# A change to a kernel

A Trainium2 kernel in raw Bass. Each change is traced through the code before it is run; then its result is given, and at the end why.

## The inputs

From the reference program:

~~~python
D_MODEL = 1024
BATCH = 1
SEQ = 1024
DEPTH = 1
DEC_BATCH = 8
DEC_SEQ = 4
PAST_LEN = 8192
PAGE_SIZE = 128
D_CONV = D_MODEL // 2
D_POOL = D_MODEL - D_CONV
D_MIX = D_CONV + D_POOL
CONV_WIDTH = 31
CONV_CTX = CONV_WIDTH - 1
CONV_HEADS = 8
POOL_WINDOWS = (2, 4, 8, 16)
N_POOL_GROUPS = len(POOL_WINDOWS)
POOL_GROUP = D_POOL // N_POOL_GROUPS
POOL_CTX = max(POOL_WINDOWS) - 1
N_MEM = 256
X_HEADS = 4
X_HEAD_DIM = D_MODEL // X_HEADS
D_FF = 4 * D_MODEL
LN_EPS = 1e-5
DN_ALPHA = (2.0 * DEPTH) ** 0.25
DN_BETA = (8.0 * DEPTH) ** -0.25
kernel_name = "hybrid_conv_pool_xattn_decoder_step"
_drawn_inputs = setup_inputs
def setup_inputs(seed: int = 0) -> dict:
    key = jax.random.key(seed)
    ks = iter(jax.random.split(key, 40))
    nrm = lambda shape, scale: jax.random.normal(next(ks), shape, jnp.float32) * scale
    d_in = 2 * D_CONV + D_POOL
    return {
        "x_prompt": nrm((BATCH, SEQ, D_MODEL), 1.0),
        "x_sample": nrm((DEC_BATCH, DEC_SEQ, D_MODEL), 1.0),
        "mem_prompt": nrm((BATCH, N_MEM, D_MODEL), 1.0),
        "cache_mem_k": nrm((DEPTH, DEC_BATCH, N_MEM, X_HEADS, X_HEAD_DIM), 1.0),
        "cache_mem_v": nrm((DEPTH, DEC_BATCH, N_MEM, X_HEADS, X_HEAD_DIM), DN_BETA),
        "state_conv": nrm((DEPTH, DEC_BATCH, CONV_CTX, D_CONV), 0.5),
        "state_pool": nrm((DEPTH, DEC_BATCH, POOL_CTX, D_POOL), 1.0),
        "w_in": nrm((DEPTH, D_MODEL, d_in), D_MODEL ** -0.5),
        "b_in": nrm((DEPTH, d_in), 0.02),
        "conv_w": nrm((DEPTH, CONV_WIDTH, D_CONV), CONV_WIDTH ** -0.5),
        "conv_b": nrm((DEPTH, D_CONV), 0.02),
        "gn_g": 1.0 + nrm((DEPTH, D_CONV), 0.02),
        "gn_b": nrm((DEPTH, D_CONV), 0.02),
        "pool_w": nrm((DEPTH, N_POOL_GROUPS, POOL_GROUP, POOL_GROUP), POOL_GROUP ** -0.5),
        "pool_scale": 1.0 + nrm((DEPTH, D_POOL), 0.1),
        "w_out": nrm((DEPTH, D_MIX, D_MODEL), D_MIX ** -0.5 * DN_BETA),
        "ln1_g": 1.0 + nrm((DEPTH, D_MODEL), 0.02),
        "ln1_b": nrm((DEPTH, D_MODEL), 0.02),
        "xq_w": nrm((DEPTH, D_MODEL, D_MODEL), D_MODEL ** -0.5),
        "xk_w": nrm((DEPTH, D_MODEL, D_MODEL), D_MODEL ** -0.5),
        "xv_w": nrm((DEPTH, D_MODEL, D_MODEL), D_MODEL ** -0.5 * DN_BETA),
        "xo_w": nrm((DEPTH, D_MODEL, D_MODEL), D_MODEL ** -0.5 * DN_BETA),
        "ln2_g": 1.0 + nrm((DEPTH, D_MODEL), 0.02),
        "ln2_b": nrm((DEPTH, D_MODEL), 0.02),
        "w1": nrm((DEPTH, D_MODEL, D_FF), D_MODEL ** -0.5),
        "b1": nrm((DEPTH, D_FF), 0.02),
        "w2": nrm((DEPTH, D_FF, D_MODEL), D_FF ** -0.5 * DN_BETA),
        "b2": nrm((DEPTH, D_MODEL), 0.02),
        "ln3_g": 1.0 + nrm((DEPTH, D_MODEL), 0.02),
        "ln3_b": nrm((DEPTH, D_MODEL), 0.02),
    }
def setup_inputs(seed=0):
    import zlib
    import numpy as np
    out = dict(_drawn_inputs(seed))
    spreads = {}
    factors = {'b_in': 2.689,
     'conv_b': 6.293,
     'gn_g': 21.4,
     'gn_b': 22.128,
     'ln1_g': 2.729,
     'ln1_b': 2.741,
     'ln2_g': 2.706,
     'ln2_b': 2.747,
     'b1': 4.62,
     'b2': 18.826,
     'ln3_g': 7.581,
     'ln3_b': 8.015,
     'pool_scale': 3.84}
    for name, (base, spread) in spreads.items():
        noise = np.random.default_rng([zlib.crc32(name.encode()), seed]).standard_normal(out[name].shape)
        drawn = base * np.exp(spread * noise) if base else spread * noise
        out[name] = __import__('jax').numpy.asarray(drawn.astype(out[name].dtype))
    for name, factor in factors.items():
        out[name] = (out[name] * factor).astype(out[name].dtype)
    return out
~~~

## The kernel

This version passes the check below. Parts that the changes do not touch are left out, as marked.

~~~python
from contextlib import ExitStack
import concourse.bass as bass
from concourse import mybir
P = 128
D = 1024
NB = D // P
TP = 1024
SB, ST = 8, 4
TS = SB * ST
T = TP + TS
D_CONV = 512
CB = D_CONV // P
# ... lines 13 to 16 left out
PCTX = 15
NMEM = 256
HEADS = 4
FF = 4096
FFG = 4
GB = FF // P // FFG
ALPHA = 2.0 ** 0.25
SCALE = 256.0 ** -0.5
EPS = 1e-5
CHUNKS = ((0, 384), (384, 768), (768, 1056))
TILES = tuple(128 * t for t in range(8)) + (T - P,)
NT = len(TILES)
PIECES = [(slice(k, k + 2), *CHUNKS[0]) for k in range(0, NB, 2)]
PIECES += [(slice(k, k + 4), *c) for c in CHUNKS[1:] for k in range(0, NB, 4)]
SLAB = NB * P
EXT = TP + CTX
DEXT = ST + CTX
PEXT = TP + PCTX
DPEXT = ST + PCTX
# ... lines 36 to 43 left out
for _name, _n in (("conv_w", CB * TAPS), ("b_in", 12), ("conv_b", 4), ("gn_g", 4), ("gn_b", 4), ("pool_scale", 4),
                  ("ln1_g", 8), ("ln1_b", 8), ("ln2_g", 8), ("ln2_b", 8), ("ln3_g", 8), ("ln3_b", 8),
                  ("b1", 32), ("b2", 8), ("ramp", 4 * 16), ("eps", 1), ("half", 62)):
# ... lines 47 to 51 left out
SIX = {b: 1 for b in range(6)}
LN_MEAN = {6: 2, 7: 1}
ROWS = (NB, NB, NB - 1)
SUMMED = (0, 7, 14, 20)
E2_LAST = (("E2L", 2), ("E2L", 5), ("E2M", 0), ("E2M", 3), ("E2L", 2), ("E2L", 5), ("E2N", 7), ("E2M", 3))
def times(n, banks):
    return {b: n * k for b, k in banks.items()}
LINEAR = (times(4, SIX), (2, 5))
SCORE, TURNED, VALUES, DSCORE, DTURNED, DPICK = (6, 7, 0), (1, 4), (2, 5), 3, 5, 2
BY_CHUNK = {2: 0}
UP = FF // P
S_ST = S_FF + UP
# ... lines 64 to 66 left out
VU = (UP - NB) // 2
# ... lines 68 to 74 left out
HT = T // 2
FORMS = ("11", "s2", "s1", "s3", "s4", "12", "22")
FORM_HIGHS = (0, 2, 5, 6, 3, 1, 4)
KEPT = UP - NB
# ... lines 79 to 87 left out
def mapped(banks):
    return {ATT_BANKS[b]: n for b, n in banks.items()}
ONE_BANK = ({0: 4, 3: 4}, (0, 3))
HALVES = (times(4, {0: 1, 1: 1, 3: 1, 4: 1}), ())
MEAN_AT = ((6, 7, 4, 5), (3, 6, 7, 4), (4, 5, 6, 7))
RSTD_AT = ((4, 5, 6, 7), (4, 5, 6, 7), (1, 2, 6, 7))
ONE_EACH = [{b: 1 for b in at} for at in (*MEAN_AT, *RSTD_AT)]
E1_STAGE = ("E1", "E1B", "E1C", "E1D")
STAGES = [("IN", times(6, SIX), (2, 5)), ("K", *ONE_BANK), ("V", {0: 1, 1: 1, 3: 1, 4: 1}, (3, 4)),
          ("PM", {b: 3 for b in POOL_BANKS}, ()), ("E1", SIX, (5,)), ("GM", {6: 1}, ()),
          ("M0", ONE_EACH[0], ()), ("M1", ONE_EACH[1], ()), ("M2", ONE_EACH[2], ()), ("E1B", SIX, (5,)), ("GV", {6: 1}, ()),
          ("R0", ONE_EACH[3], ()), ("E1C", SIX, (5,)), ("R1", ONE_EACH[4], ()), ("E1D", SIX, (5,)), ("R2", ONE_EACH[5], ()),
          ("E2", *HALVES), ("E2L", {2: 2, 5: 2}, (5,)), ("C1", LN_MEAN, ()), ("T1", SIX, ()),
          ("E2M", {0: 1, 3: 2}, (3,)), ("E2N", {7: 1}, ()),
          ("XQ", *LINEAR), ("ATT", {6: 6, 7: 5, 0: 5, 1: 8, 4: 8, 2: 8, 5: 8}, ()), ("DS", {DSCORE: 1}, (DSCORE,)),
          ("C2", {6: 1, 7: 1}, ()), ("DEC", {DTURNED: 1, DPICK: 1, 6: 2, 7: 2}, tuple(range(8))),
# ... lines 104 to 110 stand in the diff
    FREED[_name], FILLED[_name] = dict(_n), dict(_f)
    for _b, _k in _uses.items():
        _n[_b] += _k
        _f[_b] += 0 if _b in _silent else _k
def decoder_step(nc, hidden, xT, memT, slabs, pool_w, params, consts, conv_state, pool_state, dec_kv,
                 yT, kT, v_out, conv_p, conv_s, pool_p, pool_s):
    f32, f32r = mybir.dt.float32, mybir.dt.float32r
    ALU = mybir.AluOpType
    ACT = mybir.ActivationFunctionType
    AX = mybir.AxisListType.X
    ctx = ExitStack()
    BASE = 16512
    O_XH = BASE
# ... lines 124 to 126 left out
    O_KV = O_W + 6 * SLAB * 4
# ... lines 128 to 156 left out
    dkv = at("dec_kv", [P, 3, ST, 512], f32, O_XH)
# ... lines 158 to 164 left out
    gsel = at("gn_select", [P, 6, P // 2], f32, O_S + 2048)
    parts = [s[:, k, 0:TP] for k in range(2)] + [at("tap_part", [P, TP], f32, O_KV + 2 * T * 4)[:]]
    sums = at("window_sums", [P, 2, T], f32, O_KV)
    acc = at("ffn_sum", [P, NB, T], f32, O_KV)
    relu = at("relu", [P, 2, T], f32, O_KV + NB * T * 4)
    s3 = at("ln3_scratch", [P, 4, T], f32, O_XH)
# ... lines 171 to 199 left out
    inv128, inv_d, ident = con[:, 0:P], con[:, P:2 * P], con[:, 2 * P:3 * P]
    def col(name, i=0, n=1):
        c = COLS[name] + i
        return par[:, c:c + n] if isinstance(c, int) else par[:, bass.ds(c, n)]
    banks = ctx.enter_context(nc.psum_tensor("bank", [P, 8, 512], f32))
    ps = [banks[:, b, :] for b in range(8)]
    conv_sum = banks[:, 6:8, :].rearrange("p b n -> p (b n)")
    sems = {}
    def sem(name):
        if name not in sems:
            sems[name] = ctx.enter_context(nc.semaphore(name))
        return sems[name]
    full = [sem(f"bank_full{b}") for b in range(8)]
    free = [sem(f"bank_free{b}") for b in range(8)]
    split_done, used = sem("split_done"), sem("slab_used")
    class Own:
        def __init__(self, eng, name):
            self.eng, self.sem, self.n = eng, sem(name), 0
        def done(self, ins):
            ins.then_inc(self.sem, 1)
            self.n += 1
            return self.n
        def wait(self, n=None):
            self.eng.wait_ge(self.sem, self.n if n is None else n)
        def link(self, ins):
            self.done(ins)
            self.wait()
# ... lines 227 to 235 left out
    def over_blocks(ap, n=NB):
        return ap.unsqueeze(1).broadcast_to([P, n, ap.shape[-1]])
    def slab_arrived(eng, stage, n, p, c, i, last=2):
# ... lines 239 to 241 left out
        else:
            eng.wait_ge(full[b], FILLED[stage][b] + i + 1)
# ... lines 244 to 286 left out
    def _(sp):
# ... lines 288 to 345 left out
        sp.wait_ge(full[VALUES[1]], FILLED["ATT"][VALUES[1]] + 8)
# ... lines 347 to 351 left out
        def hidden_out(j):
# ... lines 353 to 355 left out
            sp.dma_start(hidden[:, UP + j, :], block_high(j).bitcast(f32)).then_inc(sem(f"hidden_out{p}"), 16)
# ... lines 357 to 434 left out
    def _(pool):
        high_done = sem("high_done")
        own = Own(pool, "pool_own")
# ... lines 438 to 440 left out
        def split(n, p, turn, own=0, slots=(wh, wl), freed=None, at=None):
# ... lines 442 to 483 left out
        def gated(i):
# ... lines 485 to 489 left out
            pool.tensor_tensor(qf[:, i, CTX + a:EXT], s[:, 3, a:TP], s[:, 2, a:TP], ALU.mult).then_inc(sem("u_done"), 1)
            pool.tensor_tensor(conv_dec(i)[:, :, CTX:DEXT], by_request(s[:, 3, TP:T]), by_request(s[:, 2, TP:T]),
                               ALU.mult).then_inc(sem("u_done"), 1)
# ... lines 493 to 498 left out
        def widen(g, w):
# ... lines 500 to 505 left out
            if w == 1:
                pool.sem_inc(sem("tokens_read"), 1)
        def sample_products(i):
# ... lines 509 to 519 left out
            own.wait()
            pool.sem_inc(sem("sample_products"), 1)
        def window_mean(g):
# ... lines 523 to 534 left out
            pool.sem_inc(sem("delta_done"), 1)
# ... lines 536 to 538 left out
        def tap_add(products, out, part):
            pool.wait_ge(sem("tap_product_k_full"), products)
            own.done(pool.tensor_tensor(parts[out], parts[out], parts[part], ALU.add))
            own.wait()
            pool.sem_inc(sem("tap_added"), 1)
# ... lines 544 to 550 left out
        for g, wn in enumerate(WINDOWS):
            pool.tensor_scalar(col("pool_scale", g), col("pool_scale", g), 1.0 / wn, None, ALU.mult).then_inc(sem("scale_set"), 1)
# ... lines 553 to 609 left out
        pool.tensor_scalar(minus128[:], inv128, -1.0, None, ALU.mult).then_inc(sem("minus_set"), 1)
        def out_split_low(n):
            slot = n % 2
            pool.wait_ge(sem("out_w_high"), n - S_E2)
            pool.sem_inc(high_done, 1)
# ... lines 615 to 621 left out
        def squares_added(c, lo, hi):
            a, z = CHUNKS[c]
            for j in range(lo, hi):
                pool.wait_ge(sem("row_squared"), NB * c + j + 1)
                if j > 1:
                    pool.wait_ge(sem("row_added"), SUMMED[c] + j - 1)
                pool.tensor_tensor(s[:, 1, a:z], s[:, 1, a:z], squares[:, j % 4, a:z], ALU.add).then_inc(sem("row_added"), 1)
# ... lines 629 to 644 left out
        pool.sem_inc(high_done, 1)
# ... lines 646 to 649 left out
        pool.sem_inc(high_done, 1)
# ... lines 651 to 655 left out
        for c, (a, z) in enumerate(CHUNKS):
            if c < 2:
                pool.wait_ge(full[3 + c], FILLED["XQ"][3 + c] + 4)
            else:
                pool.wait_ge(used, S_XQ + 8)
            for b in range(2):
                ins = pool.tensor_tensor(xf[:, b, a:z], xh[:, b, a:z].bitcast(f32), xl[:, b, a:z].bitcast(f32), ALU.add)
                ins.then_inc(sem("x_restored") if c == 2 else sem("x_piece_restored"), 1)
# ... lines 664 to 669 left out
        for h in range(HEADS):
            part = [q[:, 2 * h:2 * h + 2, j, TP:T].bitcast(f32).rearrange("p f (n t) -> p f n t", n=SB) for j in range(2)]
            pool.tensor_tensor(qz[:, 2 * h:2 * h + 2, :, h * ST:(h + 1) * ST], part[0], part[1], ALU.add)\
# ... lines 673 to 676 left out
        for b in VALUES:
            pool.wait_ge(full[b], FILLED["ATT"][b] + 8)
# ... lines 679 to 697 left out
        def ff_low(j):
            pool.wait_ge(sem("out_w_high"), N_BY_ACT + j + 1)
            pool.sem_inc(high_done, 1)
# ... lines 701 to 710 left out
        pool.sem_inc(high_done, 2)
# ... lines 712 to 745 left out
                    form_low(G, 4 + i // 3)
        for j in range(2):
            pool.wait_ge(sem("late_w_high"), j + 1)
            pool.tensor_tensor(wl[:, j, :], raw[:, j, :], wh[:, j, :].bitcast(f32), ALU.subtract).then_inc(split_done, 1)
        for j in range(2, NB):
            pool.wait_ge(sem("late_w_high"), j + 1)
            pool.tensor_tensor(late_low[:, j - 2, :], raw[:, j % 2, :], late_high[:, j - 2, :].bitcast(f32), ALU.subtract)\
                .then_inc(split_done, 1)
        for c, (a, z) in enumerate(CHUNKS):
            for j in range(1, ROWS[c]):
                pool.wait_ge(sem("row_squared"), 24 + (NB * c + j + 1))
                if j > 1:
                    pool.wait_ge(sem("row_added"), 20 + (SUMMED[c] + j - 1))
# ... lines 759 to 764 stand in the diff
        for i, j in enumerate(BY_POOL):
            pool.wait_ge(sem("tail_centred"), i + 1)
            pool.tensor_tensor(acc[:, j, a:z], acc[:, j, a:z], s3[:, 0, a:z], ALU.mult).then_inc(sem("tail_scaled"), 1)
    @block.tensor
    def _(pe):
        def take(b, n):
            if not (isinstance(n, int) and n == 0):
                pe.wait_ge(free[b], n)
        def product(out, w_high, w_low, x_high, x_low, first, last):
            pe.matmul(out, w_high, x_high, start=first, stop=False)
            pe.matmul(out, w_high, x_low, start=False, stop=False)
            return pe.matmul(out, w_low, x_high, start=False, stop=last)
        def slab_chunk(stage, p, c, i, parts, a, z, ready, signal, slots=(wh, wl), slot=None):
            b = 3 * p + c
            slot = p if slot is None else slot
            take(b, FREED[stage][b] + i)
            for k in range(NB):
                if ready:
                    ready(c, k)
                w = slice(k * P, (k + 1) * P)
# ... lines 785 to 820 left out
        with pe.Fori(0, 4) as i:
            for p in range(2):
                pe.wait_ge(sem("split_half"), 2 * i + p + 1)
                take(3 * p, FREED["K"][3 * p] + i)
                for k in range(NB):
                    if k == 4:
                        pe.wait_ge(split_done, S_K + 2 * i + p + 1)
                    w = slice(k * P, (k + 1) * P)
                    last = product(ps[3 * p][:, 0:NMEM], wh[:, p, w], wl[:, p, w], mem[:, 0, k], mem[:, 1, k], k == 0, k == 7)
                last.then_inc(used, 1)
        def pool_map(g):
# ... lines 832 to 834 left out
            for c, (a, z) in enumerate(CHUNKS):
                turn, b = divmod(3 * g + c, 4)
                b = POOL_BANKS[b]
                take(b, FREED["PM"][b] + turn)
# ... lines 839 to 844 left out
        for i in range(2):
            for n in range(4):
                p = n % 2
                pe.wait_ge(sem("split_half"), S_V - S_K + 4 * i + n + 1)
                for mt in range(2):
                    b = 3 * mt + i
                    if n == 0:
                        take(b, FREED["V"][b])
                    if mt == 1 and i == 1:
                        pool_map(n)
                    m = slice(mt * P, (mt + 1) * P)
                    for k in range(2):
                        if mt == 0 and k == 1:
                            pe.wait_ge(split_done, S_V + 4 * i + n + 1)
                        w = slice(k * 512, (k + 1) * 512)
# ... lines 860 to 898 left out
        def gn_spread(stage, c, at_banks, row):
# ... lines 900 to 902 left out
            for i, b in enumerate(at_banks):
                rows = slice(32 * i, 32 * i + 32)
                pe.matmul(ps[b][:, 0:z - a], gsel[rows, 2 * c:2 * c + 2, :], s[rows, row, 0:z - a], start=True, stop=True,
                          tile_position=(32 * i, 0)).then_inc(full[b], 1)
# ... lines 907 to 914 left out
        pe.wait_ge(sem("gn_select"), CB)
# ... lines 916 to 935 left out
        def ln_stats(n, c):
# ... lines 937 to 942 left out
            elif n == 1:
                pe.wait_ge(sem("row_summed"), SUMMED[c + 1])
                pe.wait_ge(sem("row_joined"), NB * (c + 1))
# ... lines 946 to 956 left out
            elif n == 1:
                pe.wait_ge(sem("row_squared"), NB * (c + 1))
                pe.wait_ge(sem("row_added"), SUMMED[c + 1])
# ... lines 960 to 1179 left out
        for j, c in W1_ORDER:
# ... lines 1181 to 1183 left out
            slab_chunk("W1", p, c, j // 2, x_parts, *CHUNKS[c], x_normed(2) if j == 0 else None, used if c == 2 else full[3 * p + c],
# ... lines 1185 to 1187 left out
        def up_product(f):
# ... lines 1189 to 1193 left out
            if f < 4:
                for n in (2 * k, 2 * k + 1):
                    take(n, FREED["UP"][n])
# ... lines 1197 to 1203 left out
            for c in range(2):
                t = slice(c * HT // 2, (c + 1) * HT // 2)
                for kb in range(4):
                    w = slice(kb * P, (kb + 1) * P)
# ... lines 1208 to 1213 left out
        pairs("W1B", S_FF + 4, 0, 2, x_parts)
        def unit_product(U, i):
# ... lines 1216 to 1220 left out
            if f < 4:
                for n in (2 * k, 2 * k + 1):
                    take(n, FREED["ST"][n])
            else:
                pe.wait_ge(sem("st_added"), f - 3)
            for c in range(2):
                out = ps[2 * k + c][:, 0:HT // 2]
                t = slice(c * HT // 2, (c + 1) * HT // 2)
                for kb in range(2):
                    w = slice(kb * P, (kb + 1) * P)
# ... lines 1231 to 1239 left out
        def down_chunk(j, c):
# ... lines 1241 to 1247 left out
            take(b, FREED["W2"][b] + j // 2)
            for k in range(NB):
                if j == 0:
                    hidden_ready(c, k)
                w = slice(k * P, (k + 1) * P)
                last = product(ps[b][:, 0:z - a], high[:, slot, w], low[:, slot, w], *q_parts(k, a, z), k == 0, k == NB - 1)
            last.then_inc(used if c == 2 else full[b], 1)
        def pivot_3(c):
# ... lines 1256 to 1258 left out
            if c:
                pe.wait_ge(sem("row_summed"), 20 + (SUMMED[c]))
            take(b, FREED["C3"][b] + c // 2)
            pe.matmul(ps[b][:, 0:z - a], inv128, acc[:, 0, a:z], start=True, stop=True).then_inc(full[b], 1)
        def stats_3(c):
            a, z = CHUNKS[c]
            mean, var = ps[c][:, 0:z - a], ps[3 + c][:, 0:z - a]
            take(c, FREED["T3"][c])
            whole = c < 2
            pe.wait_ge(sem("row_summed"), 20 + (SUMMED[c + 1]))
            means = pe.matmul(mean, inv_d, s3[:, 0, a:z], start=True, stop=whole)
            pe.wait_ge(sem("row_added"), 20 + (SUMMED[c + 1]))
            take(3 + c, FREED["T3"][3 + c])
            variances = pe.matmul(var, inv_d, s3[:, 1, a:z], start=True, stop=whole)
            pe.wait_ge(sem("row_joined"), 24 + (NB * (c + 1)))
            if not whole:
                means = pe.matmul(mean, inv_d, acc[:, NB - 1, a:z], start=False, stop=True)
            means.then_inc(full[c], 1)
            pe.wait_ge(sem("row_squared"), 24 + (NB * (c + 1)))
# ... lines 1278 to 1283 stand in the diff
                if j == 1:
# ... lines 1285 to 1291 stand in the diff
        def first_high(p):
            act.wait_ge(sem(f"raw_in{p}"), 16)
            act.copy(wh[:, p, :], raw[:, p, :]).then_inc(sem("in_w_high"), 1)
        first_high(0)
        for i, (f, a, z) in enumerate(PIECES):
            if i == 4:
                first_high(1)
            act.wait_ge(sem(f"x_in{i}"), 16)
            act.copy(xh[:, f, a:z], xf[:, f, a:z]).then_inc(sem("x_high"), 1)
        act.wait_ge(sem("mem_in"), 16)
        act.copy(mem[:, 0], memf[:, 1]).then_inc(sem("mem_high"), 1)
        act.wait_ge(sem("const_in"), 32)
        def in_high(n):
            p = n % 2
            act.wait_ge(sem(f"raw_in{p}"), 16 * (n // 2 + 1))
            act.wait_ge(used, n - 1)
            act.copy(wh[:, p, :], raw[:, p, :]).then_inc(sem("in_w_high"), 1)
        def gate_part(i, n, j, func, bias):
            p = n % 2
            for c, (a, z) in enumerate(CHUNKS):
                b = slab_arrived(act, "IN", n, p, c, n // 2)
                act.activation(s[:, j, a:z], ps[b][:, 0:z - a], func, bias=col("b_in", bias)).then_inc(free[b], 1)
# ... lines 1314 to 1319 left out
        def conv_outputs(i):
# ... lines 1321 to 1323 left out
            act.dma_start(conv_s[:, i], conv_dec(i)[:, :, ST:DEXT]).then_inc(sem(f"conv_out{i}"), 16)
        def pool_inputs(g):
            n = POOLED[g]
            p, turn = n % 2, n // 2
            for c, (a, z) in enumerate(CHUNKS):
                b = slab_arrived(act, "IN", n, p, c, turn)
                zp = min(z, TP)
                ins = act.activation(qf[:, CB + g, PCTX + a:PCTX + zp], ps[b][:, 0:zp - a], ACT.Identity,
                                     bias=col("b_in", 2 * CB + g))
                if z > TP:
                    own.done(ins)
                    ins = act.activation(pool_dec(g)[:, :, PCTX:DPEXT], by_request(ps[b][:, zp - a:z - a]),
                                         ACT.Identity, bias=col("b_in", 2 * CB + g))
                ins.then_inc(free[b], 1)
                if z > TP:
                    own.wait()
                    act.wait_ge(free[b], FREED["IN"][b] + turn + 1)
        def pool_outputs(g):
# ... lines 1342 to 1347 left out
            act.dma_start(pool_s[:, g], pool_dec(g)[:, :, ST:DPEXT]).then_inc(sem(f"pool_out{g}"), 16)
# ... lines 1349 to 1352 left out
        def slab_high(n):
# ... lines 1354 to 1357 left out
            for a in range(2):
                act.copy(halves(wh, p)[:, a], raw_slots[k][:, a]).then_inc(sem("mem_w_high"), 1)
        def tap_product(i, n, part):
            act.activation(parts[part], qf[:, i, APART[i][n]:APART[i][n] + TP], ACT.Copy,
                           scale=col("conv_w", TAPS * i + APART[i][n])).then_inc(sem("tap_product_k_full"), 1)
# ... lines 1363 to 1407 left out
        for j in range(NB):
            slab_high(S_K + 2 + j)
            b = slab_arrived(act, "K", S_K + j, j % 2, 0, j // 2, last=0)
            act.copy(kf[:, j, :], ps[b][:, 0:NMEM]).then_inc(sem("tap_product_k_full"), 1)
            act.copy(kh[:, j, :], ps[b][:, 0:NMEM]).then_inc(free[b], 1)
# ... lines 1413 to 1416 left out
        def pool_high(g):
            turn, b = divmod(3 * g + 2, 4)
            b = POOL_BANKS[b]
            act.wait_ge(full[b], FILLED["PM"][b] + turn + 1)
            for c, (a, z) in enumerate(CHUNKS):
                turn, b = divmod(3 * g + c, 4)
                b = POOL_BANKS[b]
                act.wait_ge(full[b], FILLED["PM"][b] + turn + 1)
                act.activation(q[:, CB + g, 0, a:z], ps[b][:, 0:z - a], ACT.Copy, scale=col("pool_scale", g))\
                    .then_inc(sem("mix_high"), 1)
        def v_part(i):
            act.wait_ge(used, S_V + 4 * (i + 1))
            act.wait_ge(full[i], FILLED["V"][i] + 1)
            w = slice(i * 512, (i + 1) * 512)
            for mt in range(2):
                b = 3 * mt + i
                ins = act.copy(vf[:, mt, w], ps[b][:])
                if i == 0:
                    ins.then_inc(free[b], 1)
                else:
                    ins.then_inc(sem("v_full"), 1)
                    act.copy(vh[:, mt, w], ps[b][:]).then_inc(free[b], 1)
# ... lines 1439 to 1449 left out
        for mt in range(2):
            act.copy(vh[:, mt, 0:512], vf[:, mt, 0:512]).then_inc(sem("v_full"), 1)
        act.wait_ge(sem("v_full"), 4)
        act.dma_start(v_out, vf[:]).then_inc(sem("v_out"), 16)
        for i in range(CB):
            rows = slice(32 * i, 32 * i + 32)
            act.copy(gsel[rows], ident[rows, 32 * i:32 * i + 6].unsqueeze(2).broadcast_to([32, 6, P // 2])).then_inc(sem("gn_select"), 1)
        row = slice(0, CHUNKS[0][1])
        act.wait_ge(full[6], FILLED["GM"][6] + 1)
        act.copy(s[:, 1, row], ps[6][:, row]).then_inc(free[6], 1)
        act.wait_ge(free[6], FREED["GM"][6] + 1)
        act.sem_inc(sem("gn_mean"), 1)
        for c, (a, z) in enumerate(CHUNKS):
            for i, b in enumerate(MEAN_AT[c]):
                act.wait_ge(free[b], FREED[f"M{c}"][b] + 1)
                act.activation(qf[:, i, T + a:T + z], qf[:, i, a:z], ACT.Square).then_inc(sem("gn_sq"), 1)
        act.wait_ge(full[6], FILLED["GV"][6] + 1)
        act.activation(s[:, 0, row], ps[6][:, row], ACT.Sqrt, bias=col("eps")).then_inc(free[6], 1)
        def gn_outputs(c):
            a, z = CHUNKS[c]
            for i in range(CB + 1):
# ... lines 1471 to 1475 left out
                if i:
                    act.wait_ge(sem("gn_out"), CB * c + i)
                    act.copy(q[:, i - 1, 0, a:z], qf[:, i - 1, T + a:T + z]).then_inc(sem("mix_high"), 1)
        def out_high_half(n):
# ... lines 1480 to 1487 left out
            act.copy(high, raw[:, slot, :]).then_inc(sem("out_w_high"), 1)
# ... lines 1489 to 1493 left out
        def ln_1():
            def first(c):
# ... lines 1496 to 1499 left out
                act.copy(first_round[:, a:z], xf[:, 0, a:z]).then_inc(sem("first_round"), 1)
            def square(c, lo, hi):
                a, z = CHUNKS[c]
                for j in range(lo, hi):
                    act.wait_ge(sem("row_joined"), NB * c + j + 1)
                    if j > 4:
                        act.wait_ge(sem("row_added"), SUMMED[c] + j - 4)
                    act.activation(squares[:, j % 4, a:z] if j else s[:, 1, a:z], xf[:, j, a:z], ACT.Square)\
                        .then_inc(sem("row_squared"), 1)
            mean_square, std, affine = ln_parts(1, s)
# ... lines 1510 to 1535 left out
        def ln_parts(n, scr, x=xf):
            def mean_square(c):
                a, z = CHUNKS[c]
                act.wait_ge(full[c], FILLED[f"T{n}"][c] + 1)
                act.activation(scr[:, 0, a:z], ps[c][:, 0:z - a], ACT.Square).then_inc(sem("ln_mean_sq"), 1)
            def std(c):
                a, z = CHUNKS[c]
                act.wait_ge(sem("ln_var"), 3 * (n - 1) + c + 1)
                y = ps[3 + c][:, 0:z - a]
                act.activation(y, y, ACT.Sqrt, bias=col("eps")).then_inc(sem("ln_std"), 1)
            def affine(c, half):
                a, z = CHUNKS[c]
                for j in range(4 * half, 4 * half + 5):
                    if j < 4 * half + 4:
                        if j % 2 == 0:
                            act.wait_ge(sem("ln_scaled"), 4 * c + 12 * (n - 1) + j // 2 + 1)
                        act.activation(x[:, j, a:z], x[:, j, a:z], ACT.Identity, scale=col(f"ln{n}_g", j),
                                       bias=col(f"ln{n}_b", j)).then_inc(sem("x_norm"), 1)
                    if j > 4 * half and n < 3:
                        act.wait_ge(sem("x_norm"), NB * (3 * (n - 1) + c) + j)
                        act.copy(xh[:, j - 1, a:z], xf[:, j - 1, a:z]).then_inc(sem("x_norm_high"), 1)
# ... lines 1557 to 1566 left out
        def ln_chunks(n, scr):
            mean_square, std, affine = ln_parts(n, scr)
# ... lines 1569 to 1574 left out
            def late_square(k):
# ... lines 1576 to 1581 left out
                act.activation(out, xf[:, SECOND[k], a:z], ACT.Square).then_inc(sem("ln_sq_late"), 1)
            def ff_high(j):
# ... lines 1584 to 1586 left out
                act.copy(keep_high[:, 2 + j, :] if j < 2 else wh[:, p, :], raw[:, p, :]).then_inc(sem("out_w_high"), 1)
# ... lines 1588 to 1639 left out
        def prob_t_high(i, hh):
            for t in range(2):
                b = TURNED[t]
                act.wait_ge(full[b], FILLED["ATT"][b] + 2 * i + hh + 1)
                if i:
                    act.wait_ge(full[VALUES[1]], FILLED["ATT"][VALUES[1]] + 2 * i + hh - 1)
                act.copy(pth[:, hh, :, t * P:(t + 1) * P], ps[b][:].rearrange("p (j n) -> p j n", j=4))\
                    .then_inc(sem("prob_t_high"), 1)
        def o_high(i, hh):
            for j in range(2):
                b = VALUES[j]
                act.wait_ge(full[b], FILLED["ATT"][b] + 2 * i + hh + 1)
# ... lines 1652 to 1672 left out
        for g in range(2):
            y = ps[DSCORE][:, g * NMEM:(g + 1) * NMEM]
            act.activation(y, y, ACT.Exp, bias=small[:, 48 + g:49 + g], accum_out=small[:, 50 + g:51 + g]).then_inc(sem("dec_exp"), 1)
        def dec_prob_t():
            act.wait_ge(sem("dec_pt_full"), 1)
            act.copy(dpt[:].rearrange("p m n -> p (m n)"), ps[DTURNED][:]).then_inc(free[DTURNED], 1)
        def dec_out(g, half):
# ... lines 1680 to 1682 left out
            act.copy(dout[:, half * 512:(half + 1) * 512], ps[6 + half][:]).then_inc(free[6 + half], 1)
        def pivot_kept(stage, c, b):
            a, z = CHUNKS[c]
            act.wait_ge(full[b], FILLED[stage][b] + 1)
            act.copy(s[:, 2, a:z], ps[b][:, 0:z - a]).then_inc(free[b], 1)
        def square_12(j):
# ... lines 1689 to 1692 left out
            act.activation(s[:, 3 if j else 1, 0:z], xf[:, j, 0:z], ACT.Square).then_inc(sem("ln_sq"), 1)
# ... lines 1694 to 1706 left out
        act.copy(q[:, :, 0, TP:T], ps[DPICK][:, 0:NMEM].rearrange("p (f n) -> p f n", n=TS)).then_inc(sem("o_high"), 1)
# ... lines 1708 to 1710 left out
        def form_high(G, *which):
            for i in which:
# ... lines 1713 to 1716 left out
                act.copy(forms_high[G % 2][:, i], forms_full[G % 2][:, i]).then_inc(sem("form_high"), 1)
        def w_form_high(U, i):
# ... lines 1719 to 1727 left out
            act.copy(wh_forms[:, f % 8, :], weight_source(U, i)).then_inc(sem("w_form_high"), 1)
        def up_high_out(j, squares_before):
            act.wait_ge(sem("square"), squares_before)
            act.copy(block_high(j), relu[:, j % 2, :]).then_inc(sem("unit_high"), 1)
# ... lines 1732 to 1735 left out
        def sum_begin(*blocks):
            for j in blocks:
                act.activation(acc[:, j, :], xh[:, j, :].bitcast(f32), ACT.Identity, scale=ALPHA, bias=col("b2", j)).then_inc(sem("sum_begun"), 1)
        def x_high(k):
            act.wait_ge(sem("form_sums"), k + 1)
            act.copy(xs_high[:, k], xs_full[:, k]).then_inc(sem("form_high"), 1)
        def up_high(f):
# ... lines 1743 to 1752 left out
            act.copy(wh_up[:, f % 4, :], up_source(V, i)).then_inc(sem("w_form_high"), 1)
        def up_copy(V):
# ... lines 1755 to 1757 left out
            act.copy(by_banks(up_part[:, 0, :]), pair(7 * V)).then_inc(sem("up_read"), 1)
        def up_relu(V, q, n, p, a):
# ... lines 1760 to 1763 left out
            act.activation(by_banks(y), pair(7 * V + q), ACT.Relu, bias=col("b1", 2 * V + p)).then_inc(sem("up_read"), 1)
            act.wait_ge(sem("up_read"), 5 * V + UP_READ[q])
            act.activation(y, y, ACT.Square).then_inc(sem("square"), 1)
# ... lines 1767 to 1822 left out
        def late_w_high(j):
# ... lines 1824 to 1826 left out
            if j < 2:
                act.copy(wh[:, j, :], raw[:, j, :]).then_inc(sem("late_w_high"), 1)
# ... lines 1829 to 1831 left out
            act.copy(late_high[:, j - 2, :], raw[:, j % 2, :]).then_inc(sem("late_w_high"), 1)
        def square_3(c, lo, hi):
            a, z = CHUNKS[c]
            for j in range(lo, hi):
                act.wait_ge(sem("row_joined"), 24 + (NB * c + j + 1))
                if j >= 3:
                    act.wait_ge(sem("row_added"), 20 + (SUMMED[c] + j - 2))
                act.activation(s3[:, 2 + j % 2 if j else 1, a:z], acc[:, j, a:z], ACT.Square).then_inc(sem("row_squared"), 1)
        mean_square, std, affine = ln_parts(3, s3, acc)
        late_w_high(0)
        late_w_high(1)
        late_w_high(2)
        late_w_high(3)
        late_w_high(4)
        for j in range(3):
            square_3(0, j, j + 1)
            late_w_high(5 + j)
        square_3(0, 3, NB)
        for c in (1, 2):
            square_3(c, 0, 3)
# ... lines 1852 to 1870 stand in the diff
            else:
                act.wait_ge(sem("ln_scaled"), 32 + j // 2 + 1)
            act.activation(acc[:, j, a:z], acc[:, j, a:z], ACT.Identity, scale=col("ln3_g", j), bias=col("ln3_b", j))\
                .then_inc(sem("y_by_act"), 1)
    @block.vector
    def _(dve):
        own = Own(dve, "dve_own")
        stt, tt, ts = dve.scalar_tensor_tensor, dve.tensor_tensor, dve.tensor_scalar
        def first_low(p):
            dve.wait_ge(sem("in_w_high"), p + 1)
            tt(wl[:, p, :], raw[:, p, :], wh[:, p, :].bitcast(f32), ALU.subtract).then_inc(split_done, 1)
        first_low(0)
        for i, (f, a, z) in enumerate(PIECES):
# ... lines 1884 to 1891 left out
        def tap(i, k):
            u, w = qf[:, i, k:k + TP], col("conv_w", TAPS * i + k)
            if k == 0:
                dve.wait_ge(sem("u_done"), 2 * (i + 1))
                return ts(conv_sum, u, w, col("conv_b", i), ALU.mult, ALU.add)
            out = qf[:, i, 0:TP] if k == TAPS - 1 else conv_sum
            return stt(out, u, w, conv_sum, ALU.mult, ALU.add)
        def sample_conv(i):
# ... lines 1900 to 1902 left out
            for h in range(2):
                ins = dve.tensor_reduce(out[:, 2 * h:2 * h + 2], sample_part(i, h), AX, ALU.add)
                if h == 0:
                    own.done(ins)
                else:
                    ins.then_inc(sem("conv_kept"), 1)
            own.wait()
# ... lines 1910 to 1919 left out
        def mix_low(g):
            for c, (a, z) in enumerate(CHUNKS):
                b = POOL_BANKS[(3 * g + c) % 4]
                dve.wait_ge(sem("mix_high"), 3 * g + c + 1)
                stt(q[:, CB + g, 1, a:z], ps[b][:, 0:z - a], col("pool_scale", g), q[:, CB + g, 0, a:z].bitcast(f32),
                    ALU.mult, ALU.subtract).then_inc(free[b], 1)
# ... lines 1926 to 1929 left out
            dve.sem_inc(sem("mix_low"), 1)
        def e1_join(j, *chunks):
            dve.wait_ge(sem("x_restored"), j + 1)
            for c in chunks:
# ... lines 1934 to 1937 left out
                else:
                    dve.wait_ge(full[b], FILLED[E1_STAGE[j // 2]][b] + 1)
                stt(xf[:, j, a:z], xf[:, j, a:z], ALPHA, ps[b][:, 0:z - a], ALU.mult, ALU.add).then_inc(free[b], 1)
        for i in range(CB - 1):
            conv(i)
        def gn_centre(c):
            a, z = CHUNKS[c]
            for i, b in enumerate(MEAN_AT[c]):
                dve.wait_ge(full[b], FILLED[f"M{c}"][b] + 1)
                tt(qf[:, i, a:z], qf[:, i, a:z], ps[b][:, 0:z - a], ALU.subtract).then_inc(free[b], 1)
        def gn_scale(c):
            a, z = CHUNKS[c]
            for i, b in enumerate(RSTD_AT[c]):
                dve.wait_ge(full[b], FILLED[f"R{c}"][b] + 1)
                dve.wait_ge(free[MEAN_AT[c][i]], FREED[f"M{c}"][MEAN_AT[c][i]] + 1)
                tt(qf[:, i, a:z], qf[:, i, a:z], ps[b][:, 0:z - a], ALU.mult).then_inc(free[b], 1)
# ... lines 1954 to 1977 left out
        dve.reciprocal(s[:, 0, row], s[:, 0, row]).then_inc(sem("gn_rstd"), 1)
# ... lines 1979 to 1992 left out
        def norm_parts(n, scr, x=xf):
            i0 = 3 * (n - 1)
            def variance(c):
                a, z = CHUNKS[c]
                dve.wait_ge(full[3 + c], FILLED[f"T{n}"][3 + c] + 1)
                dve.wait_ge(sem("ln_mean_sq"), i0 + c + 1)
                if n == 2 and c == 2:
                    dve.wait_ge(sem("ln_d_late"), NB)
                elif n == 1:
                    dve.wait_ge(sem("row_joined"), NB * (c + 1))
                elif n == 3:
                    dve.wait_ge(sem("row_joined"), 24 + (NB * (c + 1)))
                else:
                    dve.wait_ge(sem("ln_d7"), BY_CHUNK[n] + c + 1)
                y = ps[3 + c][:, 0:z - a]
                tt(y, y, scr[:, 0, a:z], ALU.subtract).then_inc(sem("ln_var"), 1)
            def centre(c, h):
                a, z = CHUNKS[c]
                dve.wait_ge(full[c], FILLED[f"T{n}"][c] + 1)
                x4 = x[:, 4 * h:4 * h + 4, a:z]
                ins = tt(x4, x4, over_blocks(ps[c][:, 0:z - a], 4), ALU.subtract)
                if h == 0:
                    own.done(ins)
                else:
                    ins.then_inc(free[c], 1)
                    dve.wait_ge(free[c], FREED[f"T{n}"][c] + 1)
            def invert(c):
                a, z = CHUNKS[c]
                dve.wait_ge(sem("ln_std"), i0 + c + 1)
                own.link(dve.reciprocal(ps[3 + c][:, 0:z - a], ps[3 + c][:, 0:z - a]))
            def scale(c, h):
                a, z = CHUNKS[c]
                for j in (4 * h, 4 * h + 2):
                    x2 = x[:, j:j + 2, a:z]
                    tt(x2, x2, over_blocks(ps[3 + c][:, 0:z - a], 2), ALU.mult).then_inc(sem("ln_scaled"), 1)
                if h == 1:
                    dve.wait_ge(sem("ln_scaled"), 12 * (n - 1) + 4 * (c + 1))
                    dve.sem_inc(free[3 + c], 1)
# ... lines 2031 to 2041 left out
        def ln_last(n, scr, join, late):
# ... lines 2043 to 2049 left out
            variance, centre, invert, scale = norm_parts(n, scr)
# ... lines 2051 to 2085 left out
        def ln_1():
            variance, centre, invert, scale = norm_parts(1, s)
            def join(j, c):
# ... lines 2089 to 2095 left out
                else:
                    dve.wait_ge(full[b], FILLED[stage][b] + turn + 1)
                tt(xf[:, j, a:z], xf[:, j, a:z], ps[b][:, 0:z - a], ALU.add).then_inc(free[b], 1)
                dve.wait_ge(free[b], FREED[stage][b] + turn + 1)
                if j:
                    dve.sem_inc(sem("row_joined"), 1)
            def shift_first(c):
                a, z = CHUNKS[c]
                b = 6 + c % 2
                dve.wait_ge(full[b], FILLED["C1"][b] + c // 2 + 1)
                tt(xf[:, 0, a:z], xf[:, 0, a:z], ps[b][:, 0:z - a], ALU.add).then_inc(sem("row_joined"), 1)
            def add(j, c):
                a, z = CHUNKS[c]
                y = ps[6 + c % 2][:, 0:z - a]
                dve.wait_ge(sem("row_joined"), NB * c + j + 1)
                if j > 1:
                    dve.wait_ge(sem("row_summed"), SUMMED[c] + j - 1)
                tt(y if j < ROWS[c] - 1 else s[:, 0, a:z], y if j > 1 else xf[:, 0, a:z], xf[:, j, a:z], ALU.add)\
                    .then_inc(sem("row_summed"), 1)
                if j == ROWS[c] - 1:
                    dve.wait_ge(sem("row_summed"), SUMMED[c + 1])
                    dve.sem_inc(free[6 + c % 2], 1)
# ... lines 2118 to 2199 left out
        def normalise(t):
            for j in range(2):
# ... lines 2202 to 2205 left out
                for i in range(2):
                    h = 2 * j + i
                    ins = ts(prob[:, t % 2, h * NMEM:(h + 1) * NMEM], ps[b][:, i * NMEM:(i + 1) * NMEM],
# ... lines 2209 to 2262 left out
        for g in range(2):
            ins = ts(dprob[:, g, :], ps[DSCORE][:, g * NMEM:(g + 1) * NMEM], small[:, 52 + g:53 + g], None, ALU.mult)
# ... lines 2265 to 2271 left out
        def xo_join(j, c):
# ... lines 2273 to 2278 left out
            else:
                dve.wait_ge(full[b], FILLED["XO1"][b] + j // 2)
            stt(xf[:, j, a:z], xf[:, j, a:z], ALPHA, ps[b][:, 0:z - a], ALU.mult, ALU.add).then_inc(free[b], 1)
# ... lines 2282 to 2295 left out
        def join_late(k):
# ... lines 2297 to 2299 left out
            stt(xf[:, j, a:z], xf[:, j, a:z], ALPHA, ps[b][:, 0:z - a], ALU.mult, ALU.add).then_inc(free[b], 1)
            dve.wait_ge(free[b], FREED["XO2"][b] + k // 4 + 1)
            if k == 0:
                dve.sem_inc(sem("ln_y_late"), 1)
# ... lines 2304 to 2315 left out
        for j in range(NB - 2):
# ... lines 2317 to 2320 left out
            if j == 0:
                dve.sem_inc(sem("ln_y"), 1)
# ... lines 2323 to 2331 left out
        dve.sem_inc(sem("o_low"), 1)
# ... lines 2333 to 2378 left out
        def join(u, i):
            first, sixth, seventh = sums_1[:, u, :], sums_6[:, u, :], sums_7[:, u, :]
            c11, c12 = acc[:, u, 0:HT], acc[:, 4 + u, 0:HT]
            dve.wait_ge(sem("st_added"), 7 * (NU - UNITS + u) + min(i + 1, 2))
            if i == 0:
                tt(c11, c11, first, ALU.add).then_inc(sem("sums_joined"), 1)
            elif i == 1:
                tt(sixth, sixth, first, ALU.add).then_inc(sem("sums_joined"), 1)
# ... lines 2387 to 2441 left out
        def sum_set(j):
            dve.wait_ge(sem("sum_begun"), j + 1)
            ins = stt(acc[:, j, :], xl[:, j, :].bitcast(f32), ALPHA, acc[:, j, :], ALU.mult, ALU.add)
            if j >= UNITS:
                own.link(ins)
                ins = tt(acc[:, j, 0:HT], acc[:, j, 0:HT], acc[:, j, HT:T], ALU.subtract)
            ins.then_inc(sem("acc_set"), 1)
# ... lines 2449 to 2503 left out
        variance, centre, invert, scale = norm_parts(3, s3, acc)
        def block_3(c, j):
# ... lines 2506 to 2509 left out
            b = slab_arrived(dve, "W2", LATE + j, j % 2, c, j // 2)
            tt(acc[:, j, a:z], acc[:, j, a:z], ps[b][:, 0:z - a], ALU.add).then_inc(free[b], 1)
            dve.wait_ge(free[b], FREED["W2"][b] + j // 2 + 1)
            if j == 0:
                dve.sem_inc(sem("ln3_first"), 1)
                return
            if j == 1:
                dve.wait_ge(full[6 + c % 2], FILLED["C3"][6 + c % 2] + c // 2 + 1)
            for i in ((0, 1) if j == 1 else (j,)):
                tt(acc[:, i, a:z], acc[:, i, a:z], pivot, ALU.subtract).then_inc(sem("row_joined"), 1)
            dve.wait_ge(sem("row_joined"), 24 + (NB * c + j + 1))
            if j < ROWS[c]:
                if j > 1:
                    dve.wait_ge(sem("row_summed"), 20 + (SUMMED[c] + j - 1))
                tt(total if j < ROWS[c] - 1 else s3[:, 0, a:z], total if j > 1 else acc[:, 0, a:z], acc[:, j, a:z], ALU.add)\
                    .then_inc(sem("row_summed"), 1)
            if j == NB - 1:
                dve.wait_ge(sem("row_summed"), 20 + (SUMMED[c + 1]))
                dve.sem_inc(free[6 + c % 2], 1)
# ... lines 2529 to 2534 left out
        for c in (1, 2):
            blocks_3(c, 0, 3)
            variance(c - 1)
            centre(c - 1, 0)
            blocks_3(c, 3, 4)
            invert(c - 1)
            blocks_3(c, 4, 5)
            scale(c - 1, 0)
            blocks_3(c, 5, 6)
            centre(c - 1, 1)
            blocks_3(c, 6, 7)
            if c == 1:
                scale(c - 1, 1)
            blocks_3(c, 7, NB)
# ... lines 2549 to 2563 stand in the diff
    ctx.close()
def kernel(x_prompt, x_sample, mem_prompt, cache_mem_k, cache_mem_v, state_conv, state_pool,
           w_in, b_in, conv_w, conv_b, gn_g, gn_b, pool_w, pool_scale, w_out,
           ln1_g, ln1_b, xq_w, xk_w, xv_w, xo_w, ln2_g, ln2_b, w1, b1, w2, b2, ln3_g, ln3_b):
    import numpy as np
    import concourse.bacc as bacc
    from concourse import mybir as mb
    from concourse.bass_utils import run_bass_kernel_spmd as run
    def feature_major(a):
        a = np.asarray(a)
        return a.reshape(a.shape[0], -1, P).transpose(2, 1, 0)
    def blocks(w, k=NB):
        w = np.asarray(w)
        return w.reshape(k, P, -1, P).transpose(2, 1, 0, 3).reshape(-1, P, k * P)
# ... lines 2578 to 2587 left out
    halves = up[:UP - NB].reshape(VU, 2, P, 2, SLAB // 2).transpose(0, 3, 2, 1, 4).reshape(2 * VU, P, SLAB)
    ff = [up[UP - NB:UP - NB + 4], halves, up[UP - NB + 4:], quarters, blocks(down[GROUPS * 4 * P:])]
# ... lines 2590 to 2621 left out
    args["hidden"] = nc.dram_tensor("hidden", (P, UP + NB, T), mb.dt.float32, kind="Internal").ap()
# ... lines 2623 to 2632 left out
    return (y[:TP].reshape(1, TP, D), y[TP:].reshape(SB, ST, D), k, v, cp, cs, pp, pss)
~~~

## The check

Each version is built for the chip and then run in the instruction-level simulator with its race detector on. The run must end, and the outputs must be finite and agree with the reference within bounds. A version can fail by a data race, a semaphore race, a deadlock, NaN or inf, wrong values, a read of memory that it has not written, or a refusal by the build. The simulator fills memory that was never written with NaN and refuses most reads of bytes that still belong to an earlier tile.

## Change 1, to the kernel above

~~~diff
--- before.py
+++ after.py
@@ -104,7 +104,7 @@
           ("XO0", {0: 1, 1: 1, 3: 1, 4: 1}, (1, 4)), ("XO1", {0: 3, 1: 3, 3: 3, 4: 3}, ()), ("C2L", {2: 1}, ()),
           ("XO2", {b: 2 for b in LATE_BANKS}, LATE_BANKS),
           ("T2", SIX, ())]
-STAGES += [("W1", times(2, SIX), (2, 5)), ("UP", {}, ()), ("W1B", times(2, SIX), (2, 5)), ("ST", {}, ()), ("W2", *LINEAR), ("C3", LN_MEAN, ()), ("T3", SIX, ())]
+STAGES += [("W1", times(2, SIX), (2, 5)), ("UP", {}, ()), ("W1B", times(2, SIX), (2, 5)), ("ST", {}, ()), ("W2", *LINEAR), ("C3", LN_MEAN, ()), ("T3", SIX, ()), ("S3", {3: 1, 4: 1, 5: 1, 6: 1}, (3, 4, 5))]
 FREED, FILLED = {}, {}
 _n, _f = {b: 0 for b in range(8)}, {b: 0 for b in range(8)}
 for _name, _uses, _silent in STAGES:
@@ -759,6 +759,7 @@
                 pool.tensor_tensor(s3[:, 1, a:z], s3[:, 1, a:z], s3[:, 2 + j % 2, a:z], ALU.add).then_inc(sem("row_added"), 1)
         a, z = CHUNKS[2]
         pool.wait_ge(sem("tail_mean"), 1)
+        pool.wait_ge(full[5], FILLED["T3"][5] + 1)
         for j in BY_POOL:
             pool.tensor_tensor(acc[:, j, a:z], acc[:, j, a:z], s3[:, 2, a:z], ALU.subtract).then_inc(sem("tail_centred"), 1)
         pool.wait_ge(sem("tail_rstd"), 1)
@@ -1278,6 +1279,33 @@
             if not whole:
                 variances = pe.matmul(var, inv_d, s3[:, 3, a:z], start=False, stop=True)
             variances.then_inc(full[3 + c], 1)
+        def stats_last():
+            a, z = CHUNKS[2]
+            q = (z - a) // 4
+            take(2, FREED["T3"][2])
+            pe.wait_ge(sem("row_summed"), 20 + SUMMED[3])
+            pe.matmul(ps[2][:, 0:z - a], inv_d, s3[:, 0, a:z], start=True, stop=False)
+            pe.wait_ge(sem("row_joined"), 24 + NB * 3)
+            pe.matmul(ps[2][:, 0:z - a], inv_d, acc[:, NB - 1, a:z], start=False, stop=True).then_inc(full[2], 1)
+            take(5, FREED["T3"][5])
+            pe.wait_ge(sem("row_added"), 20 + SUMMED[3])
+            for o, first, last in ((0, s3[:, 0], acc[:, NB - 1]), (q, s3[:, 1], s3[:, 3])):
+                if o:
+                    pe.wait_ge(sem("row_squared"), 24 + NB * 3)
+                for rows, start in ((first, True), (last, False)):
+                    for i in range(4):
+                        ins = pe.matmul(ps[5][32 * i:32 * i + 32, o:o + q], inv_d[:, 0:32], rows[:, a + q * i:a + q * (i + 1)],
+                                        start=start, stop=not start, tile_position=(0, 32 * i))
+            ins.then_inc(full[5], 1)
+            for b in (3, 4, 6):
+                take(b, FREED["S3"][b])
+            pe.wait_ge(sem("gn_select"), 2 * CB)
+            pe.wait_ge(sem("tail_inverted"), 1)
+            for i in range(4):
+                rows = slice(32 * i, 32 * i + 32)
+                ins = pe.matmul(ps[3 + i][:, 0:q], s3[rows, 3, 0:P], s3[rows, 0, a + 2 * q:a + 3 * q], start=True, stop=True,
+                                tile_position=(32 * i, 0))
+            ins.then_inc(full[6], 1)
         for c in range(3):
             for j in range(NB):
                 down_chunk(j, c)
@@ -1285,7 +1313,7 @@
                     pivot_3(c)
                     if c:
                         stats_3(c - 1)
-        stats_3(2)
+        stats_last()
     @block.scalar
     def _(act):
         own = Own(act, "act_own")
@@ -1852,19 +1880,28 @@
             mean_square(c - 1)
             std(c - 1)
             square_3(c, 3, 6)
+            if c == 2:
+                act.wait_ge(sem("row_added"), 20 + SUMMED[1])
+                act.wait_ge(full[3], FILLED["T3"][3] + 1)
+                for i in range(4):
+                    rows = slice(32 * i, 32 * i + 32)
+                    act.copy(s3[rows, 3, 0:P], ident[rows, 32 * i:32 * i + 1].broadcast_to([32, P])).then_inc(sem("gn_select"), 1)
             affine(c - 1, 0)
             square_3(c, 6, NB)
             if c == 1:
                 affine(c - 1, 1)
         a, z = CHUNKS[2]
-        mean_square(2)
-        act.wait_ge(sem("row_added"), 20 + (SUMMED[3]))
+        w4 = (z - a) // 4
+        act.wait_ge(full[2], FILLED["T3"][2] + 1)
+        act.wait_ge(sem("row_added"), 20 + SUMMED[3])
         act.copy(s3[:, 2, a:z], ps[2][:, 0:z - a]).then_inc(sem("tail_mean"), 1)
-        std(2)
+        act.wait_ge(full[5], FILLED["T3"][5] + 1)
+        act.activation(s3[:, 0, a:a + w4], ps[5][:, 0:w4], ACT.Square).then_inc(sem("ln_mean_sq"), 1)
+        act.wait_ge(sem("ln_var"), 9)
+        act.activation(s3[:, 0, a + w4:a + 2 * w4], ps[5][:, w4:2 * w4], ACT.Sqrt, bias=col("eps")).then_inc(sem("ln_std"), 1)
         affine(1, 1)
-        act.wait_ge(sem("tail_inverted"), 1)
-        act.wait_ge(sem("ln_var"), 9)
-        act.copy(s3[:, 0, a:z], ps[5][:, 0:z - a]).then_inc(sem("tail_rstd"), 1)
+        act.wait_ge(full[6], FILLED["S3"][6] + 1)
+        act.copy(s3[:, 0, a:z].rearrange("p (i n) -> p i n", i=4), banks[:, 3:7, 0:w4]).then_inc(sem("tail_rstd"), 1)
         for j in BY_ACT:
             if j in BY_POOL:
                 act.wait_ge(sem("tail_scaled"), BY_POOL.index(j) + 1)
@@ -2549,15 +2586,22 @@
         scale(1, 1)
         a, z = CHUNKS[2]
         n = NB - len(BY_POOL)
-        variance(2)
+        w4, h = (z - a) // 4, n // 2
+        dve.wait_ge(full[5], FILLED["T3"][5] + 1)
+        dve.wait_ge(sem("ln_mean_sq"), 9)
+        tt(ps[5][:, w4:2 * w4], ps[5][:, w4:2 * w4], s3[:, 0, a:a + w4], ALU.subtract).then_inc(sem("ln_var"), 1)
         dve.wait_ge(sem("tail_mean"), 1)
-        own.done(tt(acc[:, 0:n, a:z], acc[:, 0:n, a:z], over_blocks(ps[2][:, 0:z - a], n), ALU.subtract))
-        invert(2)
-        dve.sem_inc(sem("tail_inverted"), 1)
-        dve.wait_ge(sem("tail_rstd"), 1)
+        own.done(tt(acc[:, 0:h, a:z], acc[:, 0:h, a:z], over_blocks(ps[2][:, 0:z - a], h), ALU.subtract))
+        dve.wait_ge(sem("ln_std"), 9)
+        dve.reciprocal(s3[:, 0, a + 2 * w4:a + 3 * w4], s3[:, 0, a + w4:a + 2 * w4]).then_inc(sem("tail_inverted"), 1)
+        own.done(tt(acc[:, h:n, a:z], acc[:, h:n, a:z], over_blocks(ps[2][:, 0:z - a], n - h), ALU.subtract))
+        own.wait()
+        dve.wait_ge(full[6], FILLED["S3"][6] + 1)
+        spread = banks[:, 3:7, 0:w4].unsqueeze(1).broadcast_to([P, 2, 4, w4])
         for j in range(0, n, 2):
             x2 = acc[:, j:j + 2, a:z]
-            tt(x2, x2, over_blocks(ps[5][:, 0:z - a], 2), ALU.mult).then_inc(sem("ln_scaled"), 1)
+            x2 = x2.rearrange("p j (i n) -> p j i n", i=4)
+            tt(x2, x2, spread, ALU.mult).then_inc(sem("ln_scaled"), 1)
         for j in BY_DVE:
             dve.wait_ge(sem("ln_scaled"), 32 + j // 2 + 1)
             ts(acc[:, j, a:z], acc[:, j, a:z], col("ln3_g", j), col("ln3_b", j), ALU.mult, ALU.add).then_inc(sem("y_by_dve"), 1)
~~~

### Trace

1. Hunks in order.
- STAGES: adds "S3" on banks 3, 4, 5, 6, with 3, 4, 5 silent; only `full[6]` counts.
- Pool: adds a wait on `full[5]` before the tail centring of `acc`.
- PE: `stats_last` replaces `stats_3(2)`. It writes the mean to bank 2, packed mean and mean square to bank 5 by column tiles, and the spread to banks 3 to 6 by row tiles.
- ACT loop: at c == 2, four copies build a selector in `s3[rows, 3, 0:P]` and raise `gn_select`.
- ACT tail: Square and Sqrt on packed bank 5 into `s3[:, 0]`; the copy-out reads `banks[:, 3:7]` after `full[6]`.
- DVE tail: packed variance, reciprocal in `s3[:, 0]`, split centring, scaling from `spread` over banks 3 to 6.

2. Shapes. a, z = 768, 1056; width 288, q = w4 = 72. Packed scratch in `s3[:, 0]`: 768:840 squared mean, 840:912 std, 912:984 reciprocal. Column tile i writes PSUM partitions from 32i with `tile_position=(0, 32 * i)`; row tile i reads SBUF partitions from 32i with `(32 * i, 0)`. Both match their start partitions. The four row tiles go to banks 3, 4, 5, 6, so no two share a bank. The DVE multiply has one PSUM input, `spread`, with three free dims. Whether the builder accepts `x2` rearranged to four dims is not shown.

3. Do the two groups in bank 5 spoil each other? For o = 0, four `start=True` matmuls go to four quadrants, then four accumulate. For o = 72 the `start=True` matmuls clear the bits of each quadrant again. The Trainium skill, "PSUM — Partial Sum Buffer", says `first_mm` clears bits, not data, and that matmuls start and complete in program order. The o = 0 group is finished by then, so columns 0:72 keep the mean.

4. Values. Selector rows 32i:32i+32 copy column 32i of `ident`: partition 32i is all ones, the other 31 are zero. Bank 3+i therefore receives, on all 128 partitions, partition 32i of columns 912:984, the reciprocal for tokens a+72i onward. `"p (i n) -> p i n"` with i = 4 maps those back to the same tokens. The reciprocal covers all 128 partitions, so the zero weights meet finite numbers.

5. Counts. T3 is the last stage before S3 and raises `full[5]` once: `FILLED["T3"][5] + 1` is met by the one increment. `ln_mean_sq`, `ln_var`, `ln_std`: six from layers 1 and 2, two from chunks 0 and 1, one new, giving 9 each. `gn_select`: CB = 4 earlier, 4 new, `2 * CB` = 8. `FILLED["S3"][6]` includes both C3 fills of bank 6; the last spread matmul adds one.

6. Can the takes in `stats_last` be met? `FREED["S3"][3]` and `[4]` need `scale(0, 1)` and `scale(1, 1)`, which run on DVE before the tail. `FREED["S3"][6]` needs `block_3(2, 7)`'s `sem_inc(free[6 + c % 2])`, also earlier. Bank 5 has no `S3` take: it is covered by `tail_inverted`, raised by the reciprocal, after `ln_std` 9 (ACT's Sqrt, the last reader of bank 5), after `ln_var` 9, after `ln_mean_sq` 9. The chain has no cycle. `free[5]` is no longer raised, and no printed line waits for it afterwards.

7. Selector write at c == 2 over `s3[:, 3, 0:128]`. Earlier users are chunk 0's odd squares and pool's adds; `row_added` ≥ 20 + 7 = 27 covers the adds, which waited on `row_squared`. Chunk 0 has `whole` true, so PE does not read `s3[:, 3]` there. `full[3]` comes from `stats_3(0)`, issued at c = 1, j = 1, long before. Chunk 2 squares use 768:1056, disjoint from 0:128.

8. Packed scratch against PE reads of `s3[:, 0, a:z]`. The o = 0 matmuls read it before the `full[5]` increment, and ACT's Square waits on `full[5]`. The final copy over 768:1056 waits on `full[6]`, after PE read 912:984 and, through `tail_inverted`, after DVE read 768:912. These are ordered.

9. Centring of `acc[:, 7]`, read by PE at o = 0. Pool now waits on `full[5]`; DVE waits on it before its first tail instruction. ACT's square of row 7 precedes it through `row_squared` 48. Closed for either owner of row 7.

10. Bank 2. ACT's copy raises `tail_mean`; DVE waits on `tail_mean` before both centring reads. The removed `mean_square(2)` carried the `full[2]` wait, which the new line restores. One engine at a time.

11. Bank 5 before the spread. ACT's Square reads 0:72, DVE's subtract waits on `ln_mean_sq` 9, ACT's Sqrt waits on `ln_var` 9. Strictly serial.

12. Banks 3 to 6 after the spread. ACT runs `act.wait_ge(full[6], FILLED["S3"][6] + 1)` and then `act.copy(..., banks[:, 3:7, 0:w4]).then_inc(sem("tail_rstd"), 1)`. DVE runs `dve.wait_ge(full[6], FILLED["S3"][6] + 1)` and then the multiplies that read `spread = banks[:, 3:7, 0:w4]`. The removed DVE block held `dve.wait_ge(sem("tail_rstd"), 1)`, which kept DVE's reads of the reciprocal bank behind ACT's copy. Does another wait take its place?
- DVE's waits since step 11: `tail_mean`, `ln_std` 9, `own.wait()`, `full[6]`. The latest ACT instruction these cover is the Sqrt, which comes before `affine(1, 1)` and the copy.
- ACT's waits before the copy: those in `affine(1, 1)`, `ln_scaled` ≥ 4 + 24 + j // 2 + 1, that is 31 at j = 4 and 32 at j = 6, and `full[6]`. The tail multiplies raise `ln_scaled` to 33 and up; ACT waits for those only after the copy.
- So the copy and the first multiply (j = 0) are released by the same increment of `full[6]`, with no edge in either direction. Both read columns 0:72 of banks 3, 4, 5, 6 on all four quadrants.

13. Is read against read a fault? The same PSUM page says two engines on one bank and quadrant at once raise `PSUM_COLLISION`, a ScalarE read with a VectorE read included, and that colliding readers get wrong data. The missing order is in the code on every schedule; only the actual overlap depends on how long `affine(1, 1)` takes.

14. Remaining. Pool still waits on `tail_rstd` before reading `s3[:, 0, a:z]`. The store lines for `yT` are left out.

15. Weighing. Counts, values and the SBUF reuses close at the lines named above, and no deadlock appears. The one open place is step 12: ACT's copy and DVE's multiplies read banks 3 to 6 with nothing ordering them. A build refusal of the new access patterns is possible but not shown by any printed line. The forecast is a PSUM bank conflict between ScalarE and VectorE, reported as a data race.

Verdict before the run: it fails with a data race (chance of passing: 12 in 100).

### Result

The version failed with a data race.

~~~text
PsumBankConflict: PSUM bank conflict (core 0): DVE READ(bank) and the earlier Activation READ(bank) both use PSUM bank 3, partitions 0-31, and nothing orders them: the earlier instruction is Activation instruction #995 and engine DVE is only synchronized with Activation instructions through #990.
Prior Instruction I-13378 : ACT TensorCopy wait:S[bank_full6]>=20 out=[dt.float32@ln3_scratch_82_set+768:[[4224, 128], [1, 288]]] in=[dt.float32@bank_set+1536:[[4096, 128], [512, 4], [1, 72]]]  update:S[tail_rstd]++1
Current Instruction I-16058 : DVE TensorTensor wait:S[bank_full6]>=20 out=[dt.float32@ffn_sum_80_set+768:[[8448, 128], [1056, 2], [1, 288]]] in=[dt.float32@ffn_sum_80_set+768:[[8448, 128], [1056, 2], [1, 288]], dt.float32@bank_set+1536:[[4096, 128], [0, 2], [512, 4], [1, 72]]] op=AluOpType.mult  update:S[ln_scaled]++1
~~~

## Trying a fix

Step 12 found this fault. ACT #995 is the copy raising `tail_rstd`; DVE I-16058 is the first `spread` multiply. Both wait only for `bank_full6` >= 20, and DVE is synchronised through #990. The repair restores DVE's deleted wait for `tail_rstd` before the multiplies.

~~~diff
--- before.py
+++ after.py
@@ -2598,4 +2598,5 @@
         own.wait()
         dve.wait_ge(full[6], FILLED["S3"][6] + 1)
+        dve.wait_ge(sem("tail_rstd"), 1)
         spread = banks[:, 3:7, 0:w4].unsqueeze(1).broadcast_to([P, 2, 4, w4])
         for j in range(0, n, 2):
~~~

ACT's copy alone raises `tail_rstd`, so every multiply now follows its reads of banks 3 to 6. No cycle arises: before that copy ACT needs `ln_scaled` only up to 32, given by `scale(1, 1)`, and `full[6]`, which needs `tail_inverted`, raised by DVE earlier. The remaining risk is a second fault behind the first, such as in the reuse of `s3` or in a left-out line. The printed orders close, so a pass is likely. Chance of passing: 87 in 100.

The patched version passed the check.

The run confirms that this order closes the conflict and that nothing else in the check fails; the patched version was not run on a chip. The wait is a cure. It gives up only the overlap of ACT's copy with DVE's multiplies and keeps the rest of the change. Waiting in ACT for the multiplies would also order the pair, but would hold back Pool, which waits for `tail_rstd`. DVE's own wait for `full[6]` is now redundant.

## Why change 1 failed

The rule is that two engines may not use one PSUM bank and 32-partition quadrant at once, two reads included. It comes from the Trainium skill, "PSUM — Partial Sum Buffer".

Before the change, ACT's copy and DVE's multiplies both read `ps[5]`, and `dve.wait_ge(sem("tail_rstd"), 1)` held the multiplies behind the copy.

On a chip, overlapping reads would end with error status 1004 and mostly wrong data. How often they would overlap was not run.

The trace in hindsight. Step 12 decided it: it listed the removed `tail_rstd` wait and found both readers released by one `full[6]` increment; step 13 supplied the rule. The build doubt of steps 2 and 15 is settled, as the kernel built and ran. The patched version differs from the failing one by one wait, so the closures of steps 3 to 11 stood in the simulator. Steps 5 and 6 rested on left-out lines: the calls behind the six earlier increments, the body of `blocks_3` that reaches `block_3(2, 7)`, and any wait on `free[5]`. Step 6's "`free[5]` is no longer raised" is wrong if read as an effect of the change: the removed tail lines, `variance(2)` and `invert(2)` included, did not raise it either. Nothing turned on this. Step 14 left the `yT` stores unseen.

To carry over. When two engines read or write the same PSUM bank and 32-partition quadrant, two reads included, check that a wait orders one access after the other; a semaphore that releases both does not. List every wait that leaves with the removed lines.
